# A change to a kernel

A Trainium2 kernel in raw Bass. Each change is traced through the code before it is run; then its result is given, and at the end why.

## The inputs

From the reference program:

~~~python
D_MODEL = 1024
BATCH = 1
SEQ = 512
DEPTH = 2
GRID_W = 64
CTX_LEN = 256
N_MIXERS = 2
N_MLA = (DEPTH + 1) // 2
N_HYENA = DEPTH // 2
MLA_HEADS = 16
QK_NOPE = 64
QK_ROPE = 32
QK_DIM = QK_NOPE + QK_ROPE
V_HEAD = 64
Q_LORA = 512
KV_LORA = 256
ROPE_THETA = 10000.0
Q_BLOCK = 128
HY_BANDS = 16
HY_POS_DIM = 1 + 2 * HY_BANDS
HY_FILTER_HIDDEN = 64
HY_DECAY_SLOW = math.log(100.0) / 1.5
HY_DECAY_FAST = math.log(100.0) / 0.3
HY_FILTER_INIT = 0.02
D_FF = 2816
EPS = 1e-6
F32 = jnp.float32
DEPTH_2 = 1
SSM_WIDTH = D_MODEL // 2
SSM_GROUP_SIZE = 16
SSM_GROUPS = SSM_WIDTH // SSM_GROUP_SIZE
SSM_STATE = 64
DT_MIN = 1e-3
DT_MAX = 1e-1
POOL_WIDTH = D_MODEL // 2
POOL_WINDOWS = (2, 4, 8, 16)
POOL_GROUPS = len(POOL_WINDOWS)
POOL_GROUP = POOL_WIDTH // POOL_GROUPS
N_IN = 2 * SSM_WIDTH + 2 * POOL_WIDTH + 2 * D_MODEL
_drawn_inputs = setup_inputs
def setup_inputs(seed=0):
    out = dict(first_inputs(seed))
    for name, value in second_inputs(seed + 1).items():
        if name != "x":
            out[name + "_2"] = value
    return out
def setup_inputs(seed=0):
    import zlib
    import numpy as np
    out = dict(_drawn_inputs(seed))
    spreads = {}
    factors = {'mla_g_q': 8.0,
     'hy_b_out': 8.0,
     'ffn_conv_b': 2.734,
     'b_in_2': 7.982,
     'ssm_log_dt_2': 45.384,
     'ssm_lam_re_2': 64.0,
     'ssm_lam_im_2': 38.432,
     'ssm_b_re_2': 54.736,
     'ssm_b_im_2': 58.968,
     'ssm_c_re_2': 56.36,
     'ssm_c_im_2': 55.88,
     'ssm_b_glu_2': 54.767}
    for name, (base, spread) in spreads.items():
        noise = np.random.default_rng([zlib.crc32(name.encode()), seed]).standard_normal(out[name].shape)
        drawn = base * np.exp(spread * noise) if base else spread * noise
        out[name] = jnp.asarray(drawn.astype(out[name].dtype))
    for name, factor in factors.items():
        out[name] = (out[name] * factor).astype(out[name].dtype)
    return out
~~~

## The kernel

This version passes the check below. Parts that the changes do not touch are left out, as marked.

~~~python
import math
from contextlib import ExitStack, contextmanager
import numpy as np
import concourse.bass as bass
from concourse import mybir
F32 = mybir.dt.float32
F32R = mybir.dt.float32r
ALU = mybir.AluOpType
ACT = mybir.ActivationFunctionType
AX = mybir.AxisListType
ds = bass.ds
P = 128
# ... lines 13 to 32 left out
HID_F = 64
# ... lines 34 to 61 left out
SPECTRUM_AT = [FIRST_TILE["hyin"] + n + 1 + i for i, n in enumerate(SPECTRUM_AFTER)]
# ... lines 63 to 91 left out
def build(nc, a):
    with ExitStack() as ctx:
# ... lines 94 to 105 left out
        X = place("X", [P, KD, L], F32)
        HH = place("HH", [P, KD, L], F32R)
# ... lines 108 to 183 left out
        FPACK = Region(hidl_at + 4 * 12 * L).put("FPACK", [HID_F, 644])
        FW1, FW2, FPAR = FPACK[0:2 * HY_BANDS + 1, 0:64], FPACK[:, 64:128], FPACK[:, 128:132]
        ZT = FPACK[0:2 * HY_BANDS + 1, 132:644]
# ... lines 187 to 224 left out
        for n, at in enumerate((hidh_at + 4 * 4 * L, top, top, top)):
# ... lines 226 to 254 left out
        r = Region()
        UA = r.put("UA", [P, 4, L])
        ZAB = r.put("ZAB", [P, 8, L])
        cb_at = r.at
        CB2 = r.put("CB2", [P, 2, T5, NM, 2 * GC])
        ts_at = r.at
        KB2 = r.put("KB2", [P, 4, T5, P])
        ga_at = r.at
        GAB = r.put("GAB", [P, 16, L])
        PAD = 16
        ub_at = r.at
        UB = r.put("UB", [P, 4, PAD + L])
        TY = [r.put(f"TY{i}", [P, L]) for i in range(2)]
        assert r.at <= t_at
        r = Region(ga_at)
        BT = r.put("BT", [P, 2 * T5, 4, P])
        CS = r.put("CS", [P, 2, NM * NC5])
        r = Region(cb_at)
        YH = r.put("YH", [P, 4, L], F32R)
        YL = r.put("YL", [P, 4, L], F32R)
        r = Region(ts_at)
        TS = [r.put(f"TS{i}", [P, L]) for i in range(4)]
        PLH = Region(ub_at).put("PLH", [P, 4, L], F32R)
        PLL = Region(top).put("PLL", [P, 4, L], F32R)
        WX = Region(top).put("WX", [P, 4, 2, NC5])
        r = Region(t_at)
        SRE = r.put("SRE", [P, 4, 2, NC5])
        w_at = r.at
        WA = r.put("WA", [P, 4, 2, NC5])
        WB = r.put("WB", [P, 4, 2, NC5])
        SIM = r.put("SIM", [P, 4, 2, NC5])
        r = Region(t_at)
        YAH = r.put("YAH", [P, 4, L], F32R)
        YAL = r.put("YAL", [P, 4, L], F32R)
        PBUF = [Region(w_at + 4096 * i).put(f"PBUF{i}", [P, PAD + L]) for i in range(2)]
        HBG = SC[:, 120:124]
        HB = SC[:, 104:120]
        r = Region()
        MH = r.put("MH", [P, KD, L], F32R)
        ML = r.put("ML", [P, KD, L], F32R)
        d_bt = nc.dram_tensor("s5_bt", (P, 2 * T5, 4 * P), F32).ap()
        d_bb = nc.dram_tensor("s5_bb", (P, 2, NM * 2 * GC), F32).ap()
        d_cb = nc.dram_tensor("s5_cb", (P, 2, T5 * NM * 2 * GC), F32).ap()
        d_kb = nc.dram_tensor("s5_kb", (P, 4 * T5 * P), F32).ap()
        d_hs = nc.dram_tensor("hy_hs", (P, 4, 4 * 512), F32).ap()
        d_cs = nc.dram_tensor("s5_cs", (P, 2, NM * NC5), F32).ap()
        PS = ctx.enter_context(nc.psum_tensor("PS", [P, 8, 512], F32))
        def bank(n, w=512):
            return PS[:, n, 0:w]
        FK = PS[0:HID_F, 3, :]
        def par(name, k=0, n=1):
            return PAR[:, COL[name] + k:COL[name] + k + n]
        def par_at(name, k):
            return PAR[:, ds(k + COL[name], 1)]
        tile_loaded = [sem(f"tile_loaded{i}") for i in range(2)]
# ... lines 310 to 316 stand in the diff
            yhi ylo za zc silu hid hidh hidl s5_in s5a s5d zero bc bb0 bbd bt_mm bt_ev bt_out
            cb0 cbd cbd_out kmm klag ph wv sn tab_out0 tab_out1 bt_in cs_in kc_in p2ev pool plh pll
            bmm burd prd cmm gel yh yl pmm ybf ybh ybl sg yaf yah yal amm mev mrg mh ml
            half hstat hroot hroot2 hinv hsq2 hdiag hbc hnt hnh hnl rsq2 radd2 xdiag xbc oready dchain achain pchain out_done""".split()
        S = {n: sem("s_" + n) for n in names}
        FROM_ONE = "pt s_tr pv hid ml".split()
        NORMS = ["x0", "ctx", "cq", "ckx", "ckc"]
        NTILES = dict(x0=8, ctx=8, cq=4, ckx=2, ckc=2)
        NINDEX = {n: k for k, n in enumerate(NORMS)}
        NBASE, _n = {}, 0
        for n in NORMS:
            NBASE[n] = _n
            _n += NTILES[n]
        STAT_BANK = dict(x0=4, ctx=6, cq=7, ck=7)
        ROOTS = dict(x0=0, ctx=1, cq=2, ck=3)
        ROOT_AT = dict(x0=slice(0, 4), ctx=slice(4, 6), cq=slice(8, 12), ck=slice(0, 6))
        DIAGONALS = dict(x0=4, ctx=6, cq=10, ck=16)
        FIRST_DIAGONALS, FIRST_SPREADS = 16, 4
        GAIN = dict(x0=lambda k: (AB[:, 0, k:k + 1], AB[:, 1, k:k + 1]),
                    ctx=lambda k: (AB[:, 2, k:k + 1], AB[:, 3, k:k + 1]),
                    cq=lambda k: (par("gq", k), None), ckx=lambda k: (par("gkv", k), None),
                    ckc=lambda k: (par("gkv", k), None))
        HALVES = dict(ffn0=("wo", 0), hy=("down0", 1), ffn1=("hyout", 2), n2=("down1", 3), fin2=("out2", 4))
        def tok(h):
            return slice(256 * h, 256 * h + 256)
        def half_tmp(k, h):
            return PS[:, 2 + k % 2, 0:256]
        def running_squares(stage):
            return SSQ[:, :] if stage == "down0" else bank(2)
        TMP_BANKS = dict(x0=(4, 4), ctx=(4, 5), cq=(2, 3), ckx=(2, 3), ckc=(2, 3))
        KV_BANK = {(0, 0): 7, (0, 1): 1, (1, 0): 0, (1, 1): 1, (2, 0): 0, (2, 1): 1}
        RT_BANK = dict(x0=5, ctx=6, cq=5, ckx=6, ckc=7)
        def query_bank(h):
            return 0 if h == 1 else 4 + (h + 1) % 2
        def query_at(h):
            return 6 * (h // 2) + 4 * (h % 2)
        def keys_wide(p):
            return wide(0 if p else 6, LK)
        def half_gain(name, k):
            if name == "n2":
                return GG[:, k:k + 1], None
            return AB[:, 0, k:k + 1], AB[:, 1, k:k + 1]
        OUTS = dict(dq=4, kv=6, uv=12, wo=8, up0=44, down0=8, hyin=24, hyout=8, up1=44, down1=8,
                    in2a=8, zab=8, ga=8, gb=8, out2=8)
        OBASE, _n = {}, 0
        for n, k in OUTS.items():
            OBASE[n] = _n
            _n += k
        RBASE = {stage: 10 * n for stage, n in HALVES.values()}
        def mod(layer, part, k=0, n=KD):
            at = 48 * layer + KD * part + k
            return MOD[:, at:at + n]
        def wide(b, w):
            return PS[:, b:b + 2, :].rearrange("p a n -> p (a n)")[:, 0:w]
        def first_bank(b):
# ... lines 372 to 430 left out
        def pe_down0(pe, linear, mm3, chunk):
            def taps(n):
# ... lines 433 to 439 left out
                for half, w in enumerate((FW3, FW3N)):
# ... lines 441 to 473 left out
        def act_down0(act, squares, load_table):
# ... lines 475 to 479 left out
            def taps_hi(n):
                if n >= 2:
                    act.wait_ge(tile_done, FILTER_AT[n // 2 - 1] + 1)
                for q, h in enumerate((PH, QH)):
# ... lines 484 to 528 left out
        def dve_down0(dve, link, residual, add_squares, columns):
            def taps(n):
# ... lines 531 to 539 left out
                for q, (h, lo) in enumerate(((PH, PL), (QH, QLO))):
                    dve.wait_ge(S["pqh"], 2 * n + q + 1)
                    dve.tensor_tensor(lo[:, n % 2, :], bank(6 + q), h[:, n % 2, :].bitcast(F32), ALU.subtract
# ... lines 543 to 586 left out
        def pe_hyena(pe, linear, first_halves, last_halves, mm3, chunk):
# ... lines 588 to 602 left out
            def spectra(i):
# ... lines 604 to 608 left out
                for part, (b, k0) in enumerate(((4, 2), (5, 2), (2, 0), (3, 0))):
# ... lines 610 to 678 left out
        def act_hyena(act, norm_tail, squares, squares_half, load_table):
            def taken(n):
# ... lines 681 to 687 left out
                for edge, lo, hi in ((0, 1, L - 1), (1, 0, 1), (2, L - 1, L)):
                    ins = act.activation(z[:, lo:hi], src[:, lo:hi], ACT.Identity, scale=par("hcw", 24 + col),
# ... lines 690 to 726 left out
            for n in range(19, 23):
                taken(n)
                for k in (2 * (n - 19), 2 * (n - 19) + 1):
                    act.activation(X[:, k, :], X[:, k, :], ACT.Identity, bias=GG[:, k:k + 1], scale=1.0)
# ... lines 731 to 853 left out
        def dve_setup(dve, link, reduce_angle):
# ... lines 855 to 921 left out
            def scaled_inputs(part):
                dve.wait_ge(S["s5_in"], 16)
                wide_c = [s5(k).unsqueeze(2).to_broadcast([P, NM, GC]) for k in (CR5, CI5)]
                pr = [X[:, 0, :, :] for X in XB]
# ... lines 926 to 1163 left out
        def pe_second(pe, linear, first_halves, last_halves, mm3, chunk):
# ... lines 1165 to 1182 left out
            def read_out(hh):
# ... lines 1184 to 1188 left out
                for t in range(T5):
                    for i2 in range(2):
# ... lines 1191 to 1194 left out
                        for part, s in enumerate((SRE, SIM)):
# ... lines 1196 to 1248 left out
            def branches(j, i=0, per=0):
# ... lines 1250 to 1253 left out
                for c, (h, lo) in enumerate(((YAH, YAL), (PLH, PLL))):
                    for k in range(4):
                        m = mm3(bank(4 + 2 * (j % 2) + c), *chunk(place_of(t), 4 * c + k), h[:, k, :], lo[:, k, :],
# ... lines 1257 to 1270 left out
        def act_second(act, norm_tail, squares, squares_half, load_table):
# ... lines 1272 to 1334 left out
            for n in range(KD + 1, 2 * KD, 2):
                act.wait_ge(S["oready"], n + 1)
                act.dma_start(a["out"][:, n - KD:n - KD + 1, tok(1)], X[:, n - KD:n - KD + 1, tok(1)]
                              ).then_inc(S["out_done"], 16)
        def dve_second(dve, norm_halves, half_scale, link, add_squares, add_squares_half):
# ... lines 1340 to 1407 left out
            for k in range(KD):
                link(dve.scalar_tensor_tensor(X[:, k, :], X[:, k, :], par("gfin", k), bank(6), ALU.mult, ALU.mult))
# ... lines 1410 to 1427 left out
            def lo(out, src, hi, sem):
                dve.tensor_tensor(out, src, hi.bitcast(F32), ALU.subtract).then_inc(sem, 1)
# ... lines 1430 to 1433 left out
            def gated_pool_lo(g):
                dve.wait_ge(S["ybh"], g + 1)
                lo(PLL[:, g, :], TY[g % 2][:, :], PLH[:, g, :], S["ybl"])
            for k in range(4):
                dve.wait_ge(S["yh"], k + 1)
                lo(YL[:, k, :], UA[:, k, :], YH[:, k, :], S["yl"])
# ... lines 1440 to 1450 left out
            for j in range(4):
# ... lines 1452 to 1455 left out
                if j:
                    dve.wait_ge(S["yah"], j)
                    lo(YAL[:, j - 1, :], TS[j - 1][:, :], YAH[:, j - 1, :], S["yal"])
            dve.wait_ge(S["yah"], 4)
            lo(YAL[:, 3, :], TS[3][:, :], YAH[:, 3, :], S["yal"])
            dve.wait_ge(S["p2ev"], 32)
            dve.wait_ge(S["yal"], 4)
            def merged_lo(n):
                dve.wait_ge(S["mh"], n + 1)
                lo(ML[:, n, :], TY[n % 2][:, :], MH[:, n, :], S["ml"])
# ... lines 1466 to 1476 left out
                if n:
                    merged_lo(n - 1)
            merged_lo(7)
            def out(j, src, cols):
                dve.scalar_tensor_tensor(X[:, j, cols], src, 0.5, X[:, j, cols], ALU.mult, ALU.add
                                         ).then_inc(S["resid"], 1)
            def scaled(k, h):
                dve.wait_ge(S["hbc"], FIRST_SPREADS + 2 * HALVES["fin2"][1] + h + 1)
                dve.scalar_tensor_tensor(X[:, k, tok(h)], X[:, k, tok(h)], par("gfin2", k), bank(7 - h)[:, tok(h)],
                                         ALU.mult, ALU.mult).then_inc(S["oready"], 1)
            for j in range(6):
                dve.wait_ge(tile_done, FIRST_TILE["out2"] + j + 1)
                out(j, bank((OBASE["out2"] + j) % 2), slice(0, L))
                add_squares("out2", j)
            dve.wait_ge(S["half"], 9)
            out(6, bank(part_bank(6, 0))[:, tok(0)], tok(0))
            add_squares_half("out2", 0)
            dve.wait_ge(S["half"], 10)
            out(7, bank(part_bank(7, 0))[:, tok(0)], tok(0))
            half_scale("fin2", 0)
            dve.wait_ge(tile_done, FIRST_TILE["out2"] + 7)
            out(6, bank(part_bank(6, 1))[:, tok(1)], tok(1))
            add_squares_half("out2", 1)
            scaled(0, 0)
            scaled(1, 0)
            dve.wait_ge(tile_done, FIRST_TILE["out2"] + 8)
            out(7, bank(part_bank(7, 1))[:, tok(1)], tok(1))
            for k in range(2, 6):
                scaled(k, 0)
            half_scale("fin2", 1)
            for k in range(6, KD):
                scaled(k, 0)
            for k in range(KD):
                scaled(k, 1)
        block = ctx.enter_context(nc.Block())
        @block.sync
        def _(sp):
            def ring(stage, w, j, i=0, per=0):
                t = FIRST_TILE[stage] + j
                n = CHUNKS[stage] * P
                if t >= 2:
                    sp.wait_ge(tile_split, i * per + (t - 1))
                sp.dma_start(RAW[t % 2][:, 0:n],
                             w[ds(i * per + j, 1), :, :].rearrange("a p n -> p (a n)")
                             ).then_inc(tile_loaded[t % 2], 16)
            def ring_at(t, src, n):
                sp.wait_ge(tile_split, t - 1)
                sp.dma_start(RAW[t % 2][:, 0:n * P], src.rearrange("a p n -> p (a n)")).then_inc(tile_loaded[t % 2], 16)
            def mod_load(j, i=0, per=0, to=MR):
                sp.wait_ge(S["mod_used"], i * per + (j - 1))
                sp.dma_start(to[j % 2][:, :], a["modw"][ds(i * per + (j - 16), 1), :, :].rearrange("a p n -> p (a n)")
                             ).then_inc(S[f"mod_in{j % 2}"], 16)
            def mod_weights(c):
                if c >= 4:
# ... lines 1531 to 1538 stand in the diff
            mod_weights(0)
            sp.dma_start(PAR[:, :], a["par"]).then_inc(S["par_in"], 16)
            for c in range(1, 3):
                mod_weights(c)
            ring("dq", a["wdq"], 1)
            for c in range(3, 5):
                mod_weights(c)
            ring("dq", a["wdq"], 2)
            sp.dma_start(CB[:, :], a["c"].partition_broadcast(P)).then_inc(S["c_in"], 16)
            for c in range(5, 7):
                mod_weights(c)
            ring("dq", a["wdq"], 3)
            mod_weights(7)
            sp.dma_start(CTX[:, :, :], a["ctx"]).then_inc(S["ctx_in"], 16)
            for j in range(3):
                ring("kv", a["wdkv"], j)
            ring("head0", a["whead0"], 0)
            for j in range(2):
                ring("uv", a["wuv"], j)
            ring("heads", a["whead"], 0)
            sp.wait_ge(S["sqrt"], 4)
            with sp.Fori(0, 3) as i:
                for jj in range(2):
                    ring("heads", a["whead"], 1 + jj, i, 2)
                    for m in range(4):
                        mod_load(16 + 4 * jj + m, i, 8)
            mod_load(40)
            mod_load(41)
            ring("wo", a["wo"], 0)
            mod_load(42)
            mod_load(43)
            ring("wo", a["wo"], 1)
            with sp.Fori(0, 3) as i:
                for j in range(2):
# ... lines 1573 to 1579 stand in the diff
                if l == 1:
                    sp.dma_start(CBF[:, :], a["c"].partition_broadcast(P)).then_inc(S["c_in"], 16)
                    with sp.Fori(0, 4) as i:
                        for n in range(2):
                            for j in range(2):
                                ring("up1", a["wup1"], 28 + 2 * n + j, i, 4)
                            mod_load(LAST_ROWS + n, i, 2, MRF)
                if l == 0:
                    sp.dma_start(CBF[:, :], a["c"].partition_broadcast(P)).then_inc(S["c_in"], 16)
                    with sp.Fori(0, KF - LATE - 1) as i:
                        ring("up0", a["wup0"], 2 * LATE, i, 2)
                        mod_load(16 + EARLY, i, 4, MRF)
                        ring("up0", a["wup0"], 2 * LATE + 1, i, 2)
                        for m in range(1, 4):
                            mod_load(16 + EARLY + m, i, 4, MRF)
                    ring("up0", a["wup0"], NUP - 2)
                    mod_load(LAST_ROWS - 4, to=MRF)
                    ring("up0", a["wup0"], NUP - 1)
                    mod_load(LAST_ROWS - 3, to=MRF)
                    def last_rows():
                        mod_load(LAST_ROWS - 2, to=MRF)
                        mod_load(LAST_ROWS - 1, to=MRF)
                    sp_down0(sp, ring_at, last_rows)
                    sp_hyena(sp, ring)
                    continue
                with sp.Fori(0, 4) as i:
                    for j in range(4):
                        ring(f"down{l}", a[f"wdn{l}"], j, i, 4)
            sp_second(sp, ring)
            for n in range(2 * KD):
                k, cols = n % KD, tok(n // KD)
                if n > KD and n % 2:
                    continue
                sp.wait_ge(S["oready"], n + 1)
                sp.dma_start(a["out"][:, k:k + 1, cols], X[:, k:k + 1, cols]).then_inc(S["out_done"], 16)
            sp.wait_ge(S["out_done"], 16 * 2 * KD)
        @block.gpsimd
        def _(pool):
            pool.memset(ONES[:, :], 1.0).then_inc(S["pchain"], 1)
            pool.memset(SC[:, 0:1], EPS).then_inc(S["pchain"], 1)
            pool.memset(IDENT[:, :], 0.0).then_inc(S["pchain"], 1)
            for k, name in enumerate(FROM_ONE):
                pool.memset(SC[:, 32 + k:33 + k], 0.0).then_inc(S[name], 1)
            pool.wait_ge(S["pchain"], 3)
            pool.affine_select(out=IDENT[:, :], in_=IDENT[:, :], compare_op=ALU.not_equal, fill=1.0,
                               base=0, pattern=[[-1, P]], channel_multiplier=1).then_inc(S["consts"], 1)
            def split_at(t, n, i=0, per=0):
                raw, s = RAW[t % 2], place_of(t)
                if t == OWN_PLACE[3]:
                    pool.wait_ge(S["tab_out0"], 64)
                    pool.wait_ge(S["tab_out1"], 64)
                elif t - 1 in OWN_PLACE or t - 2 in OWN_PLACE:
                    pool.wait_ge(tile_done, t - 2)
                elif t >= 2 and t not in OWN_PLACE:
                    pool.wait_ge(tile_done, i * per + (t - 1))
# ... lines 1635 to 1690 left out
        def _(pe):
            def stat(name, parts):
                pe.wait_ge(S["sqrt"], ROOTS[name])
                for b, terms in enumerate(parts):
                    at = PS[:, STAT_BANK[name], b:b + 1]
                    for n, sq in enumerate(terms):
# ... lines 1697 to 1767 left out
            def last_halves(name, xh, xl, kn=KD, tiles=1):
# ... lines 1769 to 1804 left out
                if name == "fin2":
                    last_stat(1)
                    keep_busy(3, 3)
# ... lines 1808 to 1833 left out
                    part(2, 1, k)
            def mod_product(c):
                pe.wait_ge(S[f"mk_in{c % 4}"], 16 * (c // 4 + 1))
                if c:
                    pe.wait_ge(S["mk_ev"], c)
                for k in range(KD):
                    g = slice(32 * (k % 4), 32 * (k % 4) + 32)
                    m = pe.matmul(PS[g, 6, 0:256], CV[:, k, :], MK[c % 4][:, k, :], start=k < 4, stop=k >= 4)
                m.then_inc(S["mk"], 1)
            def mod_turn(c):
                pe.wait_ge(S["mk_ev"], c + 1)
                if c:
                    pe.wait_ge(S["ab"], c)
                for q in range(2):
                    m = pe.matmul(PS[:, 7, 2 * q:2 * q + 2], MROW[:, c % 2, P * q:P * q + P], SEL, start=True, stop=True)
                m.then_inc(S["mk_t"], 1)
            def query_latent(c, j):
                t = FIRST_TILE["dq"] + c // 2
                if j == 0:
                    pe.wait_ge(tile_split, t + 1)
                    pe.wait_ge(S["nl"], NBASE["x0"] + c + 1)
                at = slice(512 * (c % 2) + P * j, 512 * (c % 2) + P * j + P)
                m = mm3(bank(j), WH[t % 2][:, at], WL[t % 2][:, at], HH[:, c, :], HL[:, c, :], c == 0, c == KD - 1)
                if j == 3 and c % 2:
                    m.then_inc(tile_done, 1)
                elif c == KD - 1:
                    m.then_inc(S["latent"], 1)
            def latent_x(j, k0, k1):
                t = FIRST_TILE["kv"] + j
                if k0 == 0:
                    pe.wait_ge(tile_split, t + 1)
                    pe.wait_ge(*((S["ab"], KD), (S["cq_sq"], 1), (S["ckv_ev"], 6))[j])
                for k in range(k0, k1):
                    m = mm3(bank(KV_BANK[j, 0]), *chunk(place_of(t), k), HH[:, k, :], HL[:, k, :], k == 0, k == KD - 1)
                if k1 == KD:
                    m.then_inc(S["latent"], 1)
            def latent_ctx(j):
                t = FIRST_TILE["kv"] + j
                pe.wait_ge(*((S["cq_sq"], 2), (S["ckv_ev"], 4), (S["ckv_ev"], 8))[j])
                for k in range(KD):
                    if j == 0:
                        pe.wait_ge(S["nl"], NBASE["ctx"] + k + 1)
                    m = mm3(bank(KV_BANK[j, 1], LC), *chunk(place_of(t), k), HCH[:, k, :], HCL[:, k, :], k == 0, k == KD - 1)
                m.then_inc(tile_done, 1)
            def filter_product(w, x):
                pe.matmul(PS[0:HID_F, 2, :], w, x, start=True, stop=True).then_inc(S["fmm"], 1)
            pe.wait_ge(S["consts"], 1)
            def keep_busy(b, count):
                for _ in range(count):
                    pe.matmul(bank(b)[:, 0:P], ONES[:, :], ONES[:, :], start=True, stop=True)
            keep_busy(4, 24)
            for n, k in enumerate((0, 4, 6)):
                pe.wait_ge(S["xadd"], n + 1)
                for b in range(4):
                    m = pe.matmul(PS[:, b, 0:1], XSQ[:, k, P * b:P * b + P], ONES[:, 0:1], start=n == 0, stop=n == 2)
# ... lines 1889 to 1902 stand in the diff
                    mod_turn(c + 1)
                query_latent(c, 1)
                query_latent(c, 2)
                if c < KD - 2:
                    mod_product(c + 2)
                query_latent(c, 3)
            latent_x(0, 0, 4)
            pe.wait_ge(S["mk_ev"], KD)
            pe.wait_ge(S["xadd"], 4)
            stat("ctx", blocks(LC, XSQ[:, 4, 0:LC], XSQ[:, 4, LC:2 * LC]))
            latent_x(0, 4, KD)
            spread("ctx", (6, RTC))
            latent_x(1, 0, 6)
            latent_ctx(0)
            latent_x(1, 6, KD)
            pe.wait_ge(S["ckv_ev"], 2)
            pe.wait_ge(S["sq_add"], 4)
            stat("cq", blocks(L, SSQA))
            latent_ctx(1)
            spread("cq", (5, SSQA[:, 0:L]))
            latent_x(2, 0, 4)
            pe.wait_ge(S["ckv_ev"], 8)
            pe.wait_ge(S["sq_add"], 5)
            stat("ck", blocks(L, SSQK) + blocks(LC, SSQK[:, L:LK], SQT[:, L:LK]))
            latent_x(2, 4, KD)
            spread("ck", (6, RTA[:, 0:L]), (7, RTC))
            latent_ctx(2)
            def values(n):
                j, m6 = n // 6, n % 6
                t = FIRST_TILE["uv"] + j
                if m6 == 0:
                    pe.wait_ge(tile_split, t + 1)
                pe.wait_ge(*((S["qready"], 2) if n < 2 else (S["v_ev"], n - 1)))
                out = bank(4 + (n + 1) % 2)
                for k in range(2):
                    wh = WH[t % 2][:, 512 * k:512 * k + 512]
                    wl = WL[t % 2][:, 512 * k:512 * k + 512]
                    kh = CKH[:, k, m6 * P:(m6 + 1) * P]
                    kl = CKL[:, k, m6 * P:(m6 + 1) * P]
                    pe.matmul(out, kh, wh, start=k == 0, stop=False)
                    pe.matmul(out, kh, wl, start=False, stop=False)
                    m = pe.matmul(out, kl, wh, start=False, stop=k == 1)
                m.then_inc(*((S["uvp"], 1) if m6 < 5 else (tile_done, 1)))
            def project_keys(p):
                t = HEADS_AT(p)
                b = 0 if p else 6
                if p:
                    pe.wait_ge(S["sexp"], 4 * (2 * p - 1) + 3)
                for c, (lo, hi) in enumerate(((0, L), (L, LK))):
                    if p == 0:
                        pe.wait_ge(S["nl"], NBASE[("ckx", "ckc")[c]] + 2)
                    for k in range(2):
                        m = mm3(bank(b + c, hi - lo), *chunk(place_of(t), 8 + k), CKH[:, k, lo:hi], CKL[:, k, lo:hi],
                                k == 0, k == 1)
                m.then_inc(S["proj"], 1)
# ... lines 1958 to 1971 left out
            def score(h, qt):
# ... lines 1973 to 1982 left out
                for c, (lo, hi) in enumerate(((0, L), (L, LK))):
                    m = mm3(bank(b + c, hi - lo), QRH[:, q], QRL[:, q], KPH[hb][:, lo:hi], KPL[hb][:, lo:hi], True, True)
# ... lines 1985 to 1992 left out
                m.then_inc(S["s_tr"], 1)
            def value(h):
                if h == 0:
                    pe.wait_ge(S["v_ev"], 12)
                if h < 15:
                    pe.wait_ge(S["qready"], query_at(h + 1) + 2)
                else:
                    pe.wait_ge(S["olo"], 28)
                v = slice(VH * h, VH * h + VH)
                for kt in range(6):
                    pe.wait_ge(S["pt"], 8 * h + kt + 2)
                    for half in range(2):
                        m = pe.matmul(PS[VH * half:VH * half + VH, 4 + h % 2, 0:256], V[:, kt, v],
                                      PT[:, kt, tok(half)], start=kt == 0, stop=kt == 5)
                m.then_inc(S["pv"], 1)
            def head(h):
                turn(h, 0)
                turn(h, 1)
                for qt in range(4):
                    if h < 15:
                        score(h + 1, qt)
                    if h < 14:
                        project_query(h + 2, qt)
                    turn(h, qt + 2)
                if h < 14 and h % 2 == 0:
                    project_keys(h // 2 + 1)
                value(h)
            for k in range(4):
                project_query(0, k)
            project_keys(0)
            for n in range(3):
                values(n)
            score(0, 0)
            values(3)
            score(0, 1)
            values(4)
            score(0, 2)
            score(0, 3)
            for k in range(4):
                project_query(1, k)
            for n in range(5, 12):
                values(n)
            for h in range(HEADS):
                head(h)
            for j in range(2):
                linear("wo", j, HH, HL, (S["resid"], 0), heads=j == 0)
            for j in range(2, 6):
                linear("wo", j, HH, HL, (S["resid"], 0))
            last_halves("ffn0", HH, HL)
            for l in range(2):
                if l == 1:
                    pe_hyena(pe, linear, first_halves, last_halves, mm3, chunk)
                first_halves(f"up{l}", f"ffn{l}")
                def up_pair(n, i=0, per=0):
                    for j in range(2):
# ... lines 2048 to 2054 stand in the diff
                    pe.wait_ge(S["fsin"], 1)
                    filter_product(FW2, FA)
                    with pe.Fori(0, 6) as i:
                        up_pair(6, i, 2)
                    turn_drives(pe, 0)
                    up_pair(12)
                    turn_drives(pe, 1)
                    up_pair(13)
                    with pe.Fori(0, 8) as i:
                        up_pair(14, i, 2)
                else:
                    with pe.Fori(0, 9) as i:
                        up_pair(2, i, 2)
                    lag_products(pe)
                    with pe.Fori(0, 11) as i:
                        up_pair(11, i, 2)
                if l == 0:
                    pe_down0(pe, linear, mm3, chunk)
                    last_halves("hy", HIDH, HIDL, kn=11, tiles=2)
                    continue
                for j in range(2):
                    pe.wait_ge(S["zc"], NUP * (l + 1) - 1 + j)
                    linear(f"down{l}", j, HIDH, HIDL, (S["resid"], RBASE[f"down{l}"]), kn=11, tiles=2,
                           hidden=KF * l if j == 0 else None)
                with pe.Fori(0, 2) as i:
                    for j in range(2):
                        linear(f"down{l}", 2 + j, HIDH, HIDL, (S["resid"], RBASE[f"down{l}"]), i, 2, kn=11, tiles=2)
                linear(f"down{l}", 6, HIDH, HIDL, (S["resid"], RBASE[f"down{l}"]), kn=11, tiles=2)
                last_halves("n2", HIDH, HIDL, kn=11, tiles=2)
            pe_second(pe, linear, first_halves, last_halves, mm3, chunk)
        @block.scalar
        def _(act):
            def root(name, dn):
                c = ROOT_AT[name]
                act.wait_ge(S["stat"], ROOTS[name] + 1)
                if name == "x0":
                    out, src = RS[:, c].rearrange("p (b n) -> p b n", n=1), PS[:, 0:4, 0:1]
                else:
                    out, src = RS[:, c], PS[:, STAT_BANK[name], 0:c.stop - c.start]
                act.activation(out, src, ACT.Sqrt, bias=SC[:, 0:1], scale=1.0 / dn).then_inc(S["sqrt"], 1)
            def diagonals(name, dg):
                c = ROOT_AT[name]
                act.wait_ge(S["hinv"], ROOTS[name] + 1)
                for n in range(c.stop - c.start):
                    act.activation(dg[:, P * n:P * n + P], IDENT[:, :], ACT.Identity,
                                   scale=RS[:, c.start + n:c.start + n + 1]).then_inc(S["hdiag"], 1)
            def norm(name, dst, w, shift=0, only=None):
                for k in range(NTILES[name]) if only is None else only:
                    g = NBASE[name] + k
                    _, bias = GAIN[name](k)
                    out = dst[:, k, shift:shift + w]
                    src = bank(TMP_BANKS[name][k % 2], w)
                    act.wait_ge(S["nt"], g + 1)
                    if bias is None:
                        act.copy(out, src).then_inc(S["nh"], 1)
                    else:
                        act.activation(out, src, ACT.Identity, bias=bias, scale=1.0).then_inc(S["nh"], 1)
            spare = iter(range(44, 60))
            def load_table(func):
                c = next(spare)
                act.activation(SC[:, c:c + 1], SC[:, 0:1], func)
# ... lines 2116 to 2123 stand in the diff
                    act.activation(PACK[:, 0:256], PACK[:, 0:256], ACT.Silu).then_inc(S["silu_c"], 1)
            act.wait_ge(S["consts"], 1)
            load_table(ACT.Sqrt)
            def mod_evict(c):
                act.wait_ge(S["mk"], c + 1)
                if c >= 2:
                    act.wait_ge(S["mk_t"], c - 1)
                act.copy(MROW[:, c % 2, :], PS[:, 6, 0:256]).then_inc(S["mk_ev"], 1)
            root("x0", D)
            diagonals("x0", RTA[:, 0:L])
            for c in range(KD):
                norm("x0", HH, L, only=(c,))
                if c + 1 < KD:
                    mod_evict(c + 1)
                if c == 4:
                    act.wait_ge(S["c_in"], 16)
                    act.activation(CB[:, :], CB[:, :], ACT.Silu).then_inc(S["silu_c"], 1)
                elif c == 5:
                    load_table(ACT.Sqrt)
                elif c == 6:
                    act.wait_ge(S["ctx_in"], 16)
                    act.activation(XSQ[:, 4:8, :].rearrange("p a n -> p (a n)"),
                                   CTX[:, :, :].rearrange("p a n -> p (a n)"), ACT.Square).then_inc(S["xsq"], 1)
            act.dma_start(QTAB[:, :], a["qtab"]).then_inc(S["tab_in"], 16)
            act.dma_start(KCOS[:, :], a["kcos"]).then_inc(S["tab_in"], 16)
            act.dma_start(KSIN[P // 2:P, :], a["ksin"]).then_inc(S["tab_in"], 16)
            def query_input(j):
                if j < 3:
                    act.wait_ge(S["latent"], j + 1)
                else:
                    act.wait_ge(tile_done, FIRST_TILE["dq"] + 4)
                act.copy(C32[:, j, :], bank(j))
                act.activation(CQS[j][:, :], bank(j), ACT.Square).then_inc(S["cq_sq"], 1)
            def key_input(j, lo, hi):
                b = KV_BANK[j, int(lo > 0)]
                if lo == 0:
                    act.wait_ge(S["latent"], 3 + j + 1)
                else:
                    act.wait_ge(tile_done, FIRST_TILE["kv"] + j + 1)
                act.copy(CK32[:, j, lo:hi], bank(b, hi - lo)).then_inc(S["ckv_ev"], 1)
                act.activation((SSQK, SQT)[j][:, lo:hi], bank(b, hi - lo), ACT.Square).then_inc(S["ckv_ev"], 1)
            query_input(0)
            query_input(1)
            root("ctx", D)
            diagonals("ctx", RTC)
            norm("ctx", HCH, LC)
            query_input(2)
            query_input(3)
            key_input(0, 0, L)
            key_input(0, L, LK)
            key_input(1, 0, L)
            root("cq", QL)
            diagonals("cq", SSQA[:, 0:L])
            key_input(1, L, LK)
            norm("cq", CQH, L, only=(0, 1))
# ... lines 2179 to 2183 left out
            hi = slice(P // 2, P)
            act.wait_ge(tile_done, FIRST_TILE["kv"] + 3)
            for hb in range(2):
                act.copy(KPH[hb][hi, L:LK], PS[0:P // 2, KV_BANK[2, 1], 0:LC]).then_inc(S["krot"], 1)
# ... lines 2188 to 2242 left out
            for hb in range(2):
                act.copy(KPH[hb][hi, 0:L], PS[hi, 2, :]).then_inc(S["krot"], 1)
# ... lines 2245 to 2263 left out
            def squares(stage, j):
# ... lines 2265 to 2268 left out
                act.activation(SQ[j % 2][:, :] if j else running_squares(stage), X[:, j, :], ACT.Square).then_inc(S["rsq"], 1)
            def squares_half(stage, h):
# ... lines 2271 to 2274 left out
                act.activation(SQ[0][:, tok(h)], X[:, 6, tok(h)], ACT.Square).then_inc(S["rsq"], 1)
            def squares2(j):
                if 2 <= j < 6:
                    act.wait_ge(S["radd2"], j - 1)
                act.activation((bank(3), SQ2[1][:, :], SQ2[0][:, :])[(j > 0) + (j == 6)], X[:, j, :], ACT.Square, scale=par("gfin", j)
                               ).then_inc(S["rsq2"], 1)
            def norm_tail(name):
                stage, n = HALVES[name]
                def last_squares(h):
# ... lines 2284 to 2286 left out
                    act.activation(SQ[1][:, tok(h)], X[:, 7, tok(h)], ACT.Square
                                   ).then_inc(S["rsq"], 1 if name in SPLIT or h == 0 else 2)
                    if name == "n2":
                        if h == 0:
                            act.wait_ge(S["radd2"], 5)
                        act.activation(SQ2[1][:, tok(h)], X[:, 7, tok(h)], ACT.Square, scale=par("gfin", 7)
# ... lines 2293 to 2349 left out
            def ffn_up(l, i, o=0):
                n = KF * l + o
                t = FIRST_TILE[f"up{l}"] + 2 * o
                for half, buf in ((0, ZA), (1, ZG)):
# ... lines 2354 to 2360 left out
                    if half == 0:
# ... lines 2362 to 2365 left out
                        if l == 0 and o == LATE - 2:
                            act.wait_ge(S["c_in"], 32)
# ... lines 2368 to 2370 left out
                    if l == 1 and o == LAST1 - 1 and half == 1:
                        act.wait_ge(S["c_in"], 48)
# ... lines 2373 to 2424 left out
        def _(dve):
# ... lines 2426 to 2434 left out
            def norm(name, src, dst_h, dst_l, w, shift=0, between=None):
                def low(k):
# ... lines 2437 to 2439 left out
                    hi = dst_h[:, k, shift:shift + w].bitcast(F32)
                    dve.wait_ge(S["nh"], g + 1)
                    if bias is None:
                        ins = dve.tensor_tensor(dst_l[:, k, shift:shift + w], t, hi, ALU.subtract)
                    else:
                        ins = dve.scalar_tensor_tensor(dst_l[:, k, shift:shift + w], t, bias, hi, ALU.add,
# ... lines 2446 to 2492 left out
            def scaled(c):
# ... lines 2494 to 2496 left out
                dve.scalar_tensor_tensor(bank(4), X[:, c, :], AB[:, 0, c:c + 1], bank(5), ALU.mult, ALU.mult
# ... lines 2498 to 2516 left out
            dve.wait_ge(S["par_in"], 16)
# ... lines 2518 to 2544 left out
            def turn_keys():
                hi = slice(P // 2, P)
# ... lines 2547 to 2549 left out
                link(dve.tensor_tensor(PS[hi, 2, :], PS[0:P // 2, b, :], KCOS[:, :], ALU.mult))
                link(dve.tensor_tensor(C32[hi, 0, :], PS[hi, b, :], KSIN[hi, :], ALU.mult))
                dve.tensor_tensor(PS[hi, 2, :], PS[hi, 2, :], C32[hi, 0, :], ALU.add).then_inc(S["krot"], 1)
            def turned_keys_lo():
                hi = slice(P // 2, P)
                dve.wait_ge(S["krot"], 5)
                for hb in range(2):
                    dve.tensor_tensor(KPL[hb][hi, 0:L], PS[hi, 2, :], KPH[hb][hi, 0:L].bitcast(F32), ALU.subtract)
                for hb in range(2):
                    ins = dve.tensor_tensor(KPL[hb][hi, L:LK], PS[0:P // 2, KV_BANK[2, 1], 0:LC],
                                            KPH[hb][hi, L:LK].bitcast(F32), ALU.subtract)
# ... lines 2561 to 2590 left out
            def maximum(h, qt, i=0, per=0):
                c = (4 * h + qt) % 8
                dve.wait_ge(S["s_ready"], i * (4 * per) + (4 * h + qt + 1))
                dve.tensor_reduce(NMX[:, c:c + 1], wide(2 * (qt % 2), LK), AX.X, ALU.max, negate=True
# ... lines 2595 to 2641 left out
            dve.wait_ge(S["tab_in"], 48)
# ... lines 2643 to 2664 left out
            def residual(stage, j, layer, tiles=1, gate=2):
                dve.wait_ge(tile_done, tile_at(stage, j, tiles, tiles - 1) + 1)
                dve.scalar_tensor_tensor(X[:, j, :], bank((OBASE[stage] + j) % 2), mod(layer, gate, j, 1), X[:, j, :],
                                         ALU.mult, ALU.add).then_inc(S["resid"], 1)
            def residual_part(stage, j, h, layer, tiles=1, gate=2):
# ... lines 2670 to 2674 left out
                dve.scalar_tensor_tensor(X[:, j, tok(h)], bank(part_bank(j, h))[:, tok(h)], mod(layer, gate, j, 1),
                                         X[:, j, tok(h)], ALU.mult, ALU.add).then_inc(S["resid"], tiles if h else 1)
# ... lines 2677 to 2715 left out
            def norm_halves(name, second, middle=None):
                stage, n = HALVES[name]
                def scaled(k, h):
# ... lines 2719 to 2723 left out
                    dve.scalar_tensor_tensor(half_tmp(k, h), X[:, k, tok(h)], half_gain(name, k)[0],
                                             bank(7 - h)[:, tok(h)], ALU.mult, ALU.mult).then_inc(S["hnt"], 1)
                def low(k, h):
                    _, bias = half_gain(name, k)
                    hi = HH[:, k, tok(h)].bitcast(F32)
                    dve.wait_ge(S["hnh"], 16 * n + 8 * h + k + 1)
                    if bias is None:
                        ins = dve.tensor_tensor(HL[:, k, tok(h)], half_tmp(k, h), hi, ALU.subtract)
                    else:
                        ins = dve.scalar_tensor_tensor(HL[:, k, tok(h)], half_tmp(k, h), bias, hi, ALU.add,
# ... lines 2734 to 2852 left out
def constants():
# ... lines 2854 to 2876 left out
    waves = {(w, k, f): m[times[k]][:, P * f:P * f + P] for w, m in enumerate((c, s)) for k in range(4) for f in range(2)}
# ... lines 2878 to 2895 left out
def lay_out(x):
# ... lines 2897 to 2903 left out
    fpack = np.zeros((HID_F, 644), np.float32)
    fpack[0:33, 0:64], fpack[:, 64:128] = x["hy_f_w1"][0], x["hy_f_w2"][0]
    fpack[:, 128:132] = np.stack([x["hy_f_b1"][0], x["hy_f_freq1"][0], x["hy_f_b2"][0], x["hy_f_freq2"][0]], axis=1)
    g["pack"], g["fpack"] = pack, fpack
# ... lines 2908 to 2945 left out
    sp = consts.pop("spectra")
    g["whin"] = np.concatenate([hy[0:11], sp[0:1], hy[11:15], sp[1:2], hy[15:19], sp[0:1], hy[19:23], sp[1:2], hy[23:24]])
    fpack[0:33, 132:644] = consts.pop("zt")
# ... lines 2949 to 2970 left out
~~~

## The check

Each version is built for the chip and then run in the instruction-level simulator with its race detector on. The run must end, and the outputs must be finite and agree with the reference within bounds. A version can fail by a data race, a semaphore race, a deadlock, NaN or inf, wrong values, a read of memory that it has not written, or a refusal by the build. The simulator fills memory that was never written with NaN and refuses most reads of bytes that still belong to an earlier tile.

## Change 1, to the kernel above

~~~diff
--- before.py
+++ after.py
@@ -310,7 +310,7 @@
         tile_hi = sem("tile_hi")
         tile_split = sem("tile_split")
         tile_done = sem("tile_done")
-        names = """par_in x_in0 x_in1 ctx_in c_in pack_in fpack_in mk_in0 mk_in1 mk_in2 mk_in3 mod_in0 mod_in1 tab_in
+        names = """par_in x_in0 x_in1 x_in2 ctx_in c_in pack_in mk_in0 mk_in1 mk_in2 mk_in3 mod_in0 mod_in1 tab_in
             consts silu_c mod_used mk mk_ev mk_t xadd uvp modx ab stat sqrt nt nh nl xsq fmm fa fsin
             cq_sq sq_add radd latent ckv_ev krot v_ev proj qready kready s_ready smax sexp s_tr pt pv ohi
             olo rcp pnorm resid rsq hin g_in hev hz vp tapmm window pq pqh pql he hs hs_out tv uth utl dft_o hcopy zd inv iev
@@ -1531,8 +1531,8 @@
                     sp.wait_ge(S["mk"], c - 3)
                 sp.dma_start(MK[c % 4][:, :, :].rearrange("p k n -> p (k n)"), a["modk"][c, :, :]
                              ).then_inc(S[f"mk_in{c % 4}"], 16)
-            for k in range(2):
-                sp.dma_start(X[:, 4 * k:4 * k + 4, :], a["x"][:, 4 * k:4 * k + 4, :]).then_inc(S[f"x_in{k}"], 16)
+            for k, (lo, hi) in enumerate(((0, 4), (4, 6), (6, 8))):
+                sp.dma_start(X[:, lo:hi, :], a["x"][:, lo:hi, :]).then_inc(S[f"x_in{k}"], 16)
                 if k == 0:
                     sp.dma_start(PACK[:, :], a["pack"]).then_inc(S["pack_in"], 16)
             ring("dq", a["wdq"], 0)
@@ -1573,7 +1573,7 @@
                     ring("wo", a["wo"], 2 + j, i, 2)
             for l in range(2):
                 if l == 0:
-                    sp.dma_start(FPACK[:, :], a["fpack"]).then_inc(S["fpack_in"], 16)
+                    sp.dma_start(FPACK[:, :], a["fpack"]).then_inc(S["pack_in"], 16)
                 with sp.Fori(0, 14 if l else LATE) as i:
                     for j in range(2):
                         ring(f"up{l}", a[f"wup{l}"], j, i, 2)
@@ -1889,14 +1889,13 @@
             m.then_inc(S["stat"], 1)
             pe.wait_ge(S["silu_c"], 1)
             mod_product(0)
-            keep_busy(4, 2)
-            mod_turn(0)
             for b in range(4):
                 pe.wait_ge(S["hdiag"], b + 1)
                 m = pe.matmul(bank(5)[:, P * b:P * b + P], ONES[:, :], RTA[:, P * b:P * b + P], start=True, stop=True)
             m.then_inc(S["hbc"], 1)
+            mod_turn(0)
+            mod_product(1)
             keep_busy(3, 4)
-            mod_product(1)
             for c in range(KD):
                 query_latent(c, 0)
                 if c < KD - 1:
@@ -2048,7 +2047,7 @@
                         linear(f"up{l}", 2 * n + j, HH, HL, (S["zc"], NUP * l), i, per)
                 linear(f"up{l}", 3, HH, HL, (S["zc"], NUP * l))
                 if l == 0:
-                    pe.wait_ge(S["fpack_in"], 16)
+                    pe.wait_ge(S["pack_in"], 32)
                     filter_product(FW1, ZT)
                     with pe.Fori(0, 4) as i:
                         up_pair(2, i, 2)
@@ -2116,8 +2115,8 @@
             act.wait_ge(S["pchain"], 2)
             load_table(ACT.Silu)
             for k in range(4):
-                if k % 2 == 0:
-                    act.wait_ge(S[f"x_in{k // 2}"], 16)
+                if k != 1:
+                    act.wait_ge(S[f"x_in{max(k - 1, 0)}"], 16)
                 act.activation(XSQ[:, 2 * k:2 * k + 2, :], X[:, 2 * k:2 * k + 2, :], ACT.Square).then_inc(S["xsq"], 1)
                 if k == 1:
                     act.wait_ge(S["pack_in"], 16)
~~~

### Trace

1. Hunks in order.
- Names: `x_in2` is added and `fpack_in` removed. The semaphore count is unchanged.
- SP start: X arrives in three DMAs, tiles 0:4, 4:6 and 6:8, on `x_in0`, `x_in1` and `x_in2`. PACK still follows the first.
- SP, `l == 0`: the FPACK load increments `pack_in` instead of `fpack_in`.
- PE prologue: `keep_busy(4, 2)` is dropped, `mod_turn(0)` (bank 7, `mk_t`) moves behind the spread into bank 5 (`hbc`), and `mod_product(1)` (bank 6) moves before `keep_busy(3, 4)` (bank 3).
- PE up0: the wait becomes `pack_in` >= 32.
- ACT: the waits for the squares become `x_in0`, `x_in1` and `x_in2`.

2. X pieces. The ranges (0,4), (4,6), (6,8) cover tiles 0 to 7 once, with source and destination slices equal. ACT trips: k=0 waits `x_in{max(-1,0)}` = `x_in0` and reads 0:2. k=1 has no wait and reads 2:4, which `x_in0` already covers. k=2 waits `x_in1` and reads 4:6. k=3 waits `x_in2` and reads 6:8. Each semaphore carries one DMA, and each wait is for its full 16. The Trainium skill's DMA page says that only the full 16 means that the data has landed, and that with two DMAs in flight on one semaphore a wait for the first one's 16 can be met before its data has landed; here each of the three has its own. All ACT reads are covered.

3. Could another engine read X tile 6 or 7 having waited only for `x_in1`? Printed early readers of X besides ACT are the DVE `scaled(c)` lines. They multiply by `bank(5)`, whose contents come from the spread. That spread needs `hdiag`, hence `hinv`, `sqrt` and `stat`. The statistic's third trip waits `xadd` >= 3 and reads `XSQ[:, 6, ...]`, a sum over ACT's squares of tiles 6 and 7, made after `x_in2`. The body of the `xadd` producer is left out. On the printed lines, the chain carries `x_in2` to that reader. The PE's (0, 4, 6) grouping matches the new split.

4. `pack_in` now has two increments of 16. Can the ACT wait `act.wait_ge(S["pack_in"], 16)` be met by FPACK's DMA? ACT takes that wait at k=1 of its first loop, before `root("x0", D)`. SP passes `sp.wait_ge(S["sqrt"], 4)` before the heads loop, and FPACK is issued after that loop and the wo rings. The fourth `sqrt` is an ACT increment, in program order after its `pack_in` wait. So PACK's 16 have all arrived and been observed before FPACK is issued. The two are never in flight together, and the earlier wait cannot mix the increments.

5. PE's wait of 32 is then 16 + 16 exactly. It is followed by `filter_product(FW1, ZT)`, reading FPACK[0:33, 0:64] and columns 132:644, all in the one [64, 644] load. FPACK's issue does not wait for anything downstream of this PE wait: it precedes the up0 rings in SP order. No hang arises there. FPAR has readers in left-out lines. Were one still to name `S["fpack_in"]`, the dictionary lookup would fail; none of the printed lines does. The results of `fmm` come after the PE wait, so a consumer that starts from `fmm` is covered.

6. PE reorder, dependence by dependence. `mod_turn(0)` needs `mk_ev` >= 1. Who gives the first `mk_ev`? ACT's loop calls `mod_evict(c + 1)` for c = 0..6, which is seven increments for c = 1..7, and PE later waits for KD = 8. So the eviction for c=0 is elsewhere, in left-out lines, presumably DVE. It waits for `mk`, given by `mod_product(0)`, still issued first. In the old order PE waited on `mk_ev` before it issued the spread, so that eviction cannot depend on `hbc`. It is reachable in the new order too.

7. Now the reverse question: does anything before `hdiag` wait for `mk_t` >= 1? PE now waits for `hdiag` 1..4 before giving `mk_t`. ACT gives `hdiag` after `stat`, its own `sqrt` and `hinv` >= 1. On ACT, `mod_evict(c)` waits `mk_t` only for c >= 2, after norms, hence after the spread. `hinv` comes from DVE. If DVE formed AB for c=0 (waiting `mk_t`) before `hinv`, the cycle DVE -> PE -> ACT -> DVE would close. Those DVE lines, around 2498 to 2544, are left out. No printed line puts the gain first.

8. After the spread: PE `mod_turn(0)`, `mod_product(1)`, then `query_latent(0, 0)` waits `nl` >= 1. `nl` needs DVE `scaled(0)`, which needs `hbc` 1 and the gain AB, therefore `mk_t` 1. Both are now issued before the wait. In the loop, `mod_turn(1)` waits `mk_ev` 2 and `ab` 1. `mk_ev` 2 comes from ACT `mod_evict(1)`, after norm 0, needing `mk` 2 from `mod_product(1)`, already issued. A middle trip c=3 issues `mod_turn(4)` and then `mod_product(5)`, as before. At c=5 the last `mod_product(7)` is issued, and at c=6 `mod_turn(7)`. The loop is unaltered.

9. SP coupling: `mod_weights(4)` waits `mk` >= 1 and `mod_weights(5)` waits `mk` >= 2. `mod_product(1)` needs MK[1], loaded by `mod_weights(1)` before either wait. No ring or load waits for `mk_t`. The PAR load precedes `mod_weights(1)`, so it is not held back.

10. PSUM banks. Bank 3: `keep_busy(3, 4)` overwrites the x0 statistic in banks 0..3, which ACT root reads as `PS[:, 0:4, 0:1]`. The `hdiag` waits precede it on PE, and ACT gives `hdiag` only after root's output has gone through DVE's `hinv`. That closes it. The next user, `query_latent(0,3)` in bank 3, is the same engine with `start` at c == 0.

11. Bank 4: the removed `keep_busy(4, 2)` wrote it. DVE `scaled(0)` writes bank 4 after the spread, and the remaining 24 warm-up matmuls precede the spread in PE order; the skill says matmuls complete in program order. Removal takes away an access and no increment.

12. Bank 6: `mod_product(1)` waits `mk_ev` >= 1, so the reader of product 0 is done. Banks 5, 6 and 7: DVE may read bank 5 while PE writes bank 6 in `mod_product(1)`; these are different banks, and the first reader of bank 7 has `mk_t`. The `mod_turn(0)` groups each start and stop in one matmul, so a cleared zero region harms none of them.

13. MROW[:, 0] is read later than before by `mod_turn(0)`. Its next writer is `mod_evict(2)`, which waits `mk_t` >= c - 1 = 1. Closed. MROW[:, 1] is written by `mod_evict(1)`, the other slot.

14. Weighing. Values are unchanged, the shared `pack_in` is ordered by `sqrt` >= 4, and the X pieces match their waits. The riskiest item is the moved `mod_turn(0)` behind `hdiag`; its printed consumers all come after the spread, and only DVE's unseen order of `hinv` and the first gain could turn it into a hang. The riskiest shared count, `pack_in` 32, is closed by `sp.wait_ge(S["sqrt"], 4)`. The forecast is a pass.

Verdict before the run: it passes the check (chance of passing: 85 in 100).

### Result

The version passed the check. It also gave the right result on a Trainium2 chip.

## Why change 1 passed

A near version failed with a data race:

~~~text
RaceCondition: Single-core race (core 0)
READ(X_49) without proper synchronization with prior op WRITE(X_49) that updates s_x_in2 to 16, but this READ only waited on s_x_in2 >= 0. The prior op is SDMA packets on HWDGE queue of SP (qSPDynamicHW) engines 0,1,2,3,4,5,6,7,8,9,10,11,12,13,14,15 (#3 on engine 0).
Prior Instruction I-217 :  SP DMACopy out=[dt.float32@X_49_set+3072:[[4096, 128], [1, 1024]]] in=[dt.float32@in_x_set+3072:[[4096, 128], [1, 1024]]] queue=qSPDynamicHW mode=Copy oob_is_err=True cce_op=AluOpType.bypass single_packet=False ant_dge_precooked=True  update:S[s_x_in2]+=16
[cut]
~~~

From that version to this one:

~~~diff
--- before.py
+++ after.py
@@ -2116,5 +2116,5 @@
             load_table(ACT.Silu)
             for k in range(4):
-                if k % 2 == 0:
+                if k != 1:
                     act.wait_ge(S[f"x_in{max(k - 1, 0)}"], 16)
                 act.activation(XSQ[:, 2 * k:2 * k + 2, :], X[:, 2 * k:2 * k + 2, :], ACT.Square).then_inc(S["xsq"], 1)
~~~

The easiest place to break was the new third X load. SP now issues `(0, 4), (4, 6), (6, 8)` on `x_in0`, `x_in1` and `x_in2`, while ACT squares two tiles per trip. Trips k=0 and k=1 read tiles 0 to 3, covered by `x_in0`. Trip k=2 reads tiles 4 and 5 after `x_in1`. Trip k=3 reads tiles 6 and 7, and `if k != 1:` with `max(k - 1, 0)` makes it wait for `x_in2` at 16.

The near version kept `if k % 2 == 0:`. It waited at k=0 and k=2 only, so k=3 read `X[:, 6:8, :]` with no wait on `x_in2`. The message fits: the write starts at element 3072 = 6 * 512, covers 1024 = 2 * 512 elements per partition, and the read "only waited on s_x_in2 >= 0". The reader is not named; it is likely the k=3 `ACT.Square`. In the old kernel the load `4:8` came under one semaphore, so the k=2 wait also covered k=3.

The deciding rule is from the Trainium skill's DMA page: a load's data has landed only at its full increment of 16; the semaphore of a DMA issued before it says nothing about it. Whether the near version's race would corrupt a chip run is not run.

The trace in hindsight. The forecast was right. Step 2 decided it: it pairs every ACT trip with its load and closes k=3 on `x_in2`. One false step is 10: "`keep_busy(3, 4)` overwrites the x0 statistic in banks 0..3". The arguments are bank 3 and count 4, so only bank 3 is written; the `hdiag` wait still closes it. Steps 3, 6, 7 and 12 leaned on left-out lines; "presumably DVE" in step 6 is a guess. The result settles step 7's doubt, since no cycle through `hinv` and `mk_t` exists, and step 5's, since no remaining line looks up `fpack_in`. Step 14 named `pack_in` and `mod_turn(0)` as riskiest, while the near version broke at the X waits.

To carry over. When one load is split into several with a semaphore each, list the tiles every consumer trip reads and check that the guard on the wait, as well as its index, fires for each new piece.
